# A change to a kernel

A Trainium2 kernel in Tile for eight cores. Each change is traced through the code before it is run; then its result is given, and at the end why.

## The inputs

From the reference program:

~~~python
D_MODEL = 1024
BATCH = 1
SEQ = 512
DEPTH = 1
N_HEADS_NSA = 8
HEAD_DIM = 64
N_KV_GROUPS = 2
HPG = N_HEADS_NSA // N_KV_GROUPS
CMP_BLOCK = 32
CMP_STRIDE = 16
CMP_HIDDEN = 128
SEL_BLOCK = 64
N_SELECT = 16
WINDOW = 512
Q_BLOCK = 128
NSA_W = N_HEADS_NSA * HEAD_DIM
GMLP_WIDTH = 512
GMLP_GROUPS = 4
GMLP_CHUNK = 128
GMLP_GROUP_DIM = GMLP_WIDTH // GMLP_GROUPS
MEM_TOKENS = 256
MEM_HEADS = 4
MEM_HEAD_DIM = 128
MEM_W = MEM_HEADS * MEM_HEAD_DIM
D_FF = -(-8 * D_MODEL // (3 * 256)) * 256
KV_W = 2 * N_KV_GROUPS * HEAD_DIM
GATE_W = 3 * N_HEADS_NSA
IN_W = NSA_W + 3 * KV_W + 2 * GMLP_WIDTH + GATE_W
SPLITS = [NSA_W, NSA_W + KV_W, NSA_W + 2 * KV_W, NSA_W + 3 * KV_W, NSA_W + 3 * KV_W + 2 * GMLP_WIDTH]
EPS = 1e-6
NEG = -1e30
FORCE_SCORE = 1e6
kernel_name = "nsa_gmlp_griffin_gated_hybrid"
~~~

The reference program's inputs, by name, type and shape, before any split over the cores:

~~~text
x: bfloat16 [1, 512, 1024]
mem: bfloat16 [1, 256, 1024]
norm_mix: bfloat16 [1, 1024]
w_in: bfloat16 [1, 1024, 2328]
w_cmp_k1: bfloat16 [1, 2048, 128]
w_cmp_k2: bfloat16 [1, 128, 64]
w_cmp_v1: bfloat16 [1, 2048, 128]
w_cmp_v2: bfloat16 [1, 128, 64]
pe_cmp_k: bfloat16 [1, 32, 64]
pe_cmp_v: bfloat16 [1, 32, 64]
ln_sgu: bfloat16 [1, 512]
w_spatial: bfloat16 [1, 4, 128, 128]
b_spatial: bfloat16 [1, 4, 128]
w_proj_a: bfloat16 [1, 512, 1024]
w_proj_b: bfloat16 [1, 512, 1024]
w_merge: bfloat16 [1, 1024, 2048]
b_merge: bfloat16 [1, 2048]
w_out: bfloat16 [1, 1024, 1024]
norm_mem_q: bfloat16 [1, 1024]
norm_mem_kv: bfloat16 [1, 1024]
w_mq: bfloat16 [1, 1024, 512]
w_mkv: bfloat16 [1, 1024, 1024]
w_mo: bfloat16 [1, 512, 1024]
norm_ffn: bfloat16 [1, 1024]
w_gate_up: bfloat16 [1, 1024, 5632]
w_down: bfloat16 [1, 2816, 1024]
norm_final: bfloat16 [1024]
~~~

## The kernel

This version passes the check below.

~~~python
import numpy as np
from concourse import mybir
import concourse.bass as bass
BF = mybir.dt.bfloat16
F32 = mybir.dt.float32
HF = mybir.dt.float16
ACT = mybir.ActivationFunctionType
ALU = mybir.AluOpType
AX = mybir.AxisListType
ENG = mybir.EngineType
GROUPS = [list(range(8))]
ALL8 = ("core_a", "core_b", "hbm")
PAIR4 = ("core_a", "core_b")
QUAD = ("core_b", "hbm")
EPS = 1e-6
NEG = -1e30
def input_shard_spec():
    return {
        "x": (None, ALL8, None),
        "mem": (None, ALL8, None),
        "w_merge": (None, None, ALL8),
        "b_merge": (None, ALL8),
        "w_mkv": (None, None, ALL8),
        "ln_sgu": (None, ALL8),
        "w_spatial": (None, PAIR4, None, None),
        "b_spatial": (None, PAIR4, None),
        "w_cmp_k1": (None, QUAD, None),
        "w_cmp_v1": (None, QUAD, None),
        "pe_cmp_k": (None, QUAD, None),
        "pe_cmp_v": (None, QUAD, None),
    }
def exchange(tc, stream, out_ap, in_ap, *, repeat=None, rearrange=None):
    with tc.collective(replica_groups=GROUPS, shared_outs=[out_ap], sems=1, stream=stream) as cc:
        (recv,) = cc.sems
        kw = {"repeat": repeat} if repeat else {"rearrange": rearrange}
        inc = cc.remote_dma_broadcast_einops(out_ap, in_ap, remote_sem=recv, **kw)
        cc.wait_inc(recv, inc, acquire=[out_ap])
        return cc.last_trigger
def kernel(tc, ins, outs):
    nc = tc.nc
    out = outs[0]
    with tc.sbuf_pool(name="sb", bufs=1) as sb, tc.sbuf_pool(name="rot", bufs=2) as rot, \
            tc.psum_pool(name="ps", bufs=6) as ps, tc.psum_pool(name="pa", bufs=1) as pa:
        with tc.manual_schedule(engines={ENG.PE, ENG.DVE, ENG.Activation, ENG.SP}):
            body(tc, nc, ins, out, sb, rot, ps, pa)
def body(tc, nc, ins, out, sb, rot, ps, pa):
    V, S, P, T = nc.vector, nc.scalar, nc.gpsimd, nc.tensor
    def pst(shape, dtype=F32, tag="ps"):
        return ps.tile(shape, dtype, tag=tag, name=tag)
    SYNC = mybir.DependencyInfo(mybir.DependencyClass.Sync, mybir.DependencyReason.DATA)
    paced = []
    def load(dst, src, gate=None, pace=4):
        ld = nc.sync.dma_start(out=dst, in_=src)
        deps = ([paced[-pace]] if len(paced) >= pace else []) + ([gate] if gate is not None else [])
        for d in deps:
            tc.add_manual_dep(ld.ins, d.ins.name, SYNC, reason="paced load")
        paced.append(ld)
        return ld
    def small(dst, src):
        with nc.allow_non_contiguous_dma(reason="a few values"):
            return nc.sync.dma_start(out=dst, in_=src)
    def kp(ap):
        return ap.rearrange("(k p) n -> p k n", p=128)
    xm = sb.tile([96, 1024], BF, name="xm")
    nc.sync.dma_start(out=xm[0:64], in_=ins["x"][0])
    nc.sync.dma_start(out=xm[64:96], in_=ins["mem"][0])
    g_in = sb.tile([128, 16], BF, name="g_in")
    zb = sb.tile([128, 512], BF, name="zb")
    V.memset(zb[:], 0.0)
    warm = sb.tile([128, 4], F32, name="warm")
    S.activation(out=warm[:, 2:3], in_=zb[:, 0:1], func=ACT.Square)
    with nc.allow_non_contiguous_dma(reason="a few values per partition"):
        for c0, nm in ((0, "norm_mix"), (8, "norm_mem_kv")):
            nc.scalar.dma_start(out=g_in[:, c0:c0 + 8], in_=ins[nm][0].rearrange("(p k) -> p k", k=8))
    w1 = sb.tile([128, 8, 128], BF, name="w1")
    nc.sync.dma_start(out=w1[0:64], in_=ins["w_cmp_k1"][0].rearrange("(j d) h -> d j h", d=64))
    wm = sb.tile([128, 8, 256], BF, name="wm", tag="wm")
    wmv = ins["w_merge"][0].rearrange("(p k) n -> p k n", k=8)
    nc.scalar.dma_start(out=wm[:, 0:4], in_=wmv[:, 0:4])
    pid = nc.sync.partition_id()
    vpid = nc.vector.partition_id()
    grp = pid >> 2
    win = ins["w_in"][0].rearrange("(p k) n -> p k n", k=8)
    def cols(o, n):
        return win[:, :, bass.ds(o, n)]
    wA = sb.tile([128, 8, 2, 64], BF, name="wA")
    wB = sb.tile([128, 8, 2, 64], BF, name="wB")
    wC = sb.tile([128, 8, 2, 64], BF, name="wC")
    wS = sb.tile([128, 8, 68], BF, name="wS")
    wV = sb.tile([128, 8, 2, 64], BF, name="wV")
    for j in range(2):
        nc.sync.dma_start(out=wA[:, :, j, :], in_=cols(512 + 128 * j + grp * 64, 64))
    for j in range(2):
        nc.sync.dma_start(out=wC[:, :, j, :], in_=cols(1280 * j + pid * 64, 64))
    slope = 2.0 ** -(np.arange(8) + 1.0)
    bias_rows = nc.inline_tensor(
        (slope[:, None] * np.concatenate([np.arange(512), 16 * np.arange(32) + 31])[None, :]).astype(np.float16)[:, None, :],
        name="bias_rows")
    kT = sb.tile([65, 2, 512], HF, name="kT", tag="kT")
    kcmp = sb.tile([65, 31], HF, name="kcmp")
    for a in range(2):
        small(kT[64:65, a], bias_rows[bass.ds(pid, 1), :, 0:512].rearrange("a p c -> (a p) c"))
    small(kcmp[64:65], bias_rows[bass.ds(pid, 1), :, 512:543].rearrange("a p c -> (a p) c"))
    rowp = sb.tile([8, 128], BF, name="rowp")
    small(rowp[:, 0:64], ins["pe_cmp_k"][0])
    small(rowp[:, 64:128], ins["pe_cmp_v"][0])
    rows = sb.tile([18, 128], BF, name="rows")
    small(rows[0:2, :], ins["b_merge"][0].rearrange("(a b) -> a b", b=128))
    for r0, nm in ((2, "norm_mem_q"), (10, "norm_ffn")):
        small(rows[r0:r0 + 8, :], ins[nm][0].rearrange("(a b) -> a b", b=128))
    ident = sb.tile([128, 128], BF, name="ident")
    P.memset(ident[:], 0.0)
    P.affine_select(out=ident[:], in_=ident[:], compare_op=ALU.not_equal, fill=1.0, base=0,
                    pattern=[[-1, 128]], channel_multiplier=1)
    neghalf = sb.tile([128, 4], F32, name="neghalf")
    V.memset(neghalf[:], -0.5)
    idh = sb.tile([128, 128], HF, name="idh")
    V.tensor_copy(out=idh[:], in_=ident[:])
    pz = pa.tile([128, 512], F32, name="poT")
    def keep_warm(n, w=512):
        for _ in range(n):
            T.matmul(pz[:, 0:w], lhsT=zb[:, 0:128], rhs=zb[:, 0:w], start=True, stop=True, skip_group_check=True)
    keep_warm(6)
    def rstd_into(dst, ssum):
        P.tensor_tensor(out=dst, in0=ssum, in1=neghalf[0:dst.shape[0], 0:1], op=ALU.pow)
    ss = sb.tile([96, 2], F32, name="ss")
    rs = sb.tile([96, 1], F32, name="rs")
    xn = sb.tile([96, 1024], HF, name="xn")
    junk = sb.tile([96, 512], BF, name="junk")
    junkv = sb.tile([96, 512], BF, name="junkv")
    S.activation(out=junk[:], in_=xm[:, 0:512], func=ACT.Square, accum_out=ss[:, 0:1])
    V.tensor_tensor_reduce(out=junkv[:], in0=xm[:, 512:1024], in1=xm[:, 512:1024], scale=1.0, scalar=0.0,
                           op0=ALU.mult, op1=ALU.add, accum_out=ss[:, 1:2])
    V.scalar_tensor_tensor(out=ss[:, 0:1], in0=ss[:, 0:1], scalar=1024 * EPS, in1=ss[:, 1:2], op0=ALU.add, op1=ALU.add)
    rstd_into(rs[:], ss[:, 0:1])
    keep_warm(2, 256)
    V.tensor_scalar(out=xn[:, 0:704], in0=xm[:, 0:704], scalar1=rs[:], scalar2=32.0, op0=ALU.mult, op1=ALU.mult)
    V.tensor_scalar(out=xn[:, 704:1024], in0=xm[:, 704:1024], scalar1=rs[:], scalar2=32.0, op0=ALU.mult, op1=ALU.mult)
    xnv = xn[:].rearrange("p (a k) -> p k a", k=8)
    xg = sb.tile([128, 8, 64], HF, name="xg")
    mg_in = sb.tile([128, 8, 32], HF, name="mg_in")
    xall = sb.tile([128, 2, 8, 4, 64], HF, name="xall", tag="xall")
    mall = sb.tile([128, 8, 8, 32], HF, name="mall", tag="mall")
    pxt = []
    for half in range(2):
        pt = pst([128, 4, 96], HF)
        for k in range(4):
            T.transpose(pt[:, k], xnv[:, 4 * half + k], idh[0:96, 0:96])
        ks = slice(4 * half, 4 * half + 4)
        xg_done = V.tensor_tensor(out=xg[:, ks], in0=pt[:, :, 0:64], in1=g_in[:, ks].unsqueeze(2).broadcast_to([128, 4, 64]), op=ALU.mult)
        exchange(tc, f"x{half}", xall[:, half].rearrange("p r k t -> p r (k t)"), xg[:, ks].rearrange("p k t -> p (k t)"),
                 repeat="R p f -> S p R f")
        pxt.append(pt)
    keep_warm(5)
    mraw = sb.tile([128, 8, 32], HF, name="mraw")
    for half in range(2):
        S.copy(out=mraw[:, 4 * half:4 * half + 4], in_=pxt[half][:, :, 64:96])
    S.activation(out=warm[:, 3:4], in_=zb[:, 0:1], func=ACT.Gelu_apprx_tanh)
    pairm = sb.tile([128, 128], F32, name="pairm")
    P.memset(pairm[:], 0.0)
    for b in (0, 64, -64):
        P.affine_select(out=pairm[:], in_=pairm[:], compare_op=ALU.not_equal, fill=1.0, base=b,
                        pattern=[[-1, 128]], channel_multiplier=1)
    maskb = sb.tile([128, 128], BF, name="maskb")
    P.memset(maskb[:], 0.0)
    P.affine_select(out=maskb[:], in_=maskb[:], compare_op=ALU.is_ge, fill=NEG, base=0,
                    pattern=[[-1, 128]], channel_multiplier=1)
    cmask = sb.tile([128, 4, 31], BF, name="cmask")
    P.memset(cmask[:], 0.0)
    P.affine_select(out=cmask[:], in_=cmask[:], compare_op=ALU.is_ge, fill=NEG, base=-31,
                    pattern=[[128, 4], [-16, 31]], channel_multiplier=1)
    valid = sb.tile([128, 4], F32, name="valid")
    P.memset(valid[:], 1.0)
    P.affine_select(out=valid[:], in_=valid[:], compare_op=ALU.is_ge, fill=0.0, base=-31,
                    pattern=[[128, 4]], channel_multiplier=1)
    ones = sb.tile([128, 1], BF, name="ones")
    V.memset(ones[:], 1.0)
    onesf = sb.tile([64, 128], F32, name="onesf")
    V.memset(onesf[:], 1.0)
    qT = sb.tile([65, 512], HF, name="qT")
    V.memset(qT[64:65, :], 1.0)
    def columns(rowtile, n, name):
        p = pst([128, 64], BF)
        T.transpose(p[:, 0:n], rowtile[:], ident[0:n, 0:n])
        c = sb.tile([128, n], F32, name=name)
        V.tensor_copy(out=c[:], in_=p[:, 0:n])
        return c
    def xk(k):
        return xall[:, k // 4, :, k % 4, :]
    load(w1[64:128], ins["w_cmp_v1"][0].rearrange("(j d) h -> d j h", d=64), gate=xg_done)
    for j in range(2):
        load(wB[:, :, j, :], cols(768 + 256 * j + grp * 64, 64))
    load(wS[:, :, 0:64], cols(1792 + pid * 64, 64))
    small(wS[:, :, 64:67], cols(2304 + pid * 3, 3))
    w2 = sb.tile([128, 2, 64], BF, name="w2")
    small(w2[:, 0], ins["w_cmp_k2"][0])
    small(w2[:, 1], ins["w_cmp_v2"][0])
    for j in range(2):
        load(wV[:, :, j, :], cols(896 + 256 * j + grp * 64, 64))
    wmkv = sb.tile([128, 8, 128], BF, name="wmkv", tag="wmkv")
    load(wmkv[:], ins["w_mkv"][0].rearrange("(p k) n -> p k n", k=8))
    load(wm[:, 4:8], wmv[:, 4:8])
    wsp = sb.tile([128, 128], BF, name="wsp")
    small(wsp[:], ins["w_spatial"][0, 0])
    bsp = sb.tile([128, 128], BF, name="bsp")
    lng = sb.tile([128, 1], BF, name="lng")
    small(bsp[64:128], ins["b_spatial"][0, 0:1].broadcast_to([64, 128]))
    small(lng[64:128], ins["ln_sgu"][0].rearrange("(p c) -> p c", c=1))
    bsph = sb.tile([128, 128], BF, name="bsph")
    lngh = sb.tile([128, 1], F32, name="lngh")
    wab = sb.tile([128, 8, 1024], BF, name="wab")
    def load_wab(h, gate=None):
        for rh in range(2):
            for q, nm in ((0, "w_proj_a"), (64, "w_proj_b")):
                load(wab[q:q + 64, 4 * rh:4 * rh + 4, 512 * h:512 * h + 512],
                     ins[nm][0].rearrange("(r d) n -> d r n", d=64)[:, 4 * rh:4 * rh + 4, 512 * h:512 * h + 512],
                     gate=gate if rh == 0 and q == 0 else None)
    load_wab(0)
    wo = sb.tile([128, 8, 1024], BF, name="wo")
    wov = kp(ins["w_out"][0])
    load_wab(1)
    for k in range(8):
        load(wo[:, k:k + 1], wov[:, k:k + 1])
    wmo = sb.tile([128, 4, 1024], BF, name="wmo")
    for k in range(2):
        load(wmo[:, k:k + 1], kp(ins["w_mo"][0])[:, k:k + 1])
    def proj_half(p, lhs, half):
        for k in range(4 * half, 4 * half + 4):
            T.matmul(p[:].rearrange("p (r t) -> p r t", r=8), lhsT=lhs(k), rhs=xk(k), start=k == 0, stop=k == 7)
    csc = sb.tile([64, 1], F32, name="csc")
    V.tensor_scalar(out=csc[:], in0=rs[0:64], scalar1=32.0, scalar2=1.0, op0=ALU.mult, op1=ALU.min)
    dgc = sb.tile([64, 64], F32, name="dgc")
    V.tensor_scalar(out=dgc[:], in0=ident[0:64, 0:64], scalar1=csc[:], scalar2=None, op0=ALU.mult)
    pcb = pst([128, 68])
    T.matmul(pcb[:, 0:64], lhsT=onesf[:], rhs=dgc[:], start=True, stop=True)
    T.matmul(pcb[:, 64:65], lhsT=pairm[0:64], rhs=csc[:], start=True, stop=True, skip_group_check=True)
    gc = sb.tile([128, 8, 64], F32, name="gc", tag="gc")
    cb = sb.tile([128, 64], F32, name="cb")
    V.tensor_copy(out=cb[:], in_=pcb[:, 0:64])
    csi = sb.tile([128, 1], F32, name="csi")
    V.reciprocal(out=csi[:], in_=pcb[:, 64:65])
    V.tensor_scalar(out=csi[:], in0=csi[:], scalar1=32.0 * 128 ** -0.5, scalar2=None, op0=ALU.mult)
    pA, pC = pst([128, 512]), pst([128, 512])
    for half in range(2):
        proj_half(pA, lambda k: wA[:, k], half)
        proj_half(pC, lambda k: wC[:, k], half)
        if half == 0:
            peT = columns(rowp, 8, "peT")
            rcol = columns(rows, 18, "rcol")
            g_mq, g_ffn = rcol[:, 2:10], rcol[:, 10:18]
            b_mg = sb.tile([128, 2], F32, name="b_mg")
            V.tensor_scalar(out=b_mg[:], in0=rcol[:, 0:2], scalar1=0.5, scalar2=None, op0=ALU.mult)
    kc = sb.tile([128, 8, 31], HF, name="kc")
    V.tensor_tensor(out=kc[:], in0=pA[:].rearrange("p (n h j) -> p h j n", j=8, h=2)[:, bass.ds(vpid & 1, 1), :, bass.ds((vpid >> 1) & 1, 31)].rearrange("p h j n -> p (h j) n"),
                    in1=peT[:].unsqueeze(2).broadcast_to([128, 8, 31]), op=ALU.add)
    V.tensor_scalar(out=qT[0:64], in0=pC[0:64], scalar1=0.125, scalar2=None, op0=ALU.mult)
    part = sb.tile([128, 2, 31], F32, name="part")
    ph1 = [pst([128, 31]), pst([128, 31])]
    for j in range(8):
        for b in range(2):
            T.matmul(ph1[b][:], lhsT=w1[64 * b:64 * b + 64, j], rhs=kc[64 * b:64 * b + 64, j], start=j == 0, stop=j == 7)
    V.tensor_copy(out=part[:, 0], in_=ph1[0][:])
    S.copy(out=part[:, 1], in_=ph1[1][:])
    partall = sb.tile([128, 8, 62], F32, name="partall")
    exchange(tc, "cmp", partall[:], part[:].rearrange("p a b -> p (a b)"), repeat="R p f -> S p R f")
    uT = sb.tile([128, 512], HF, name="uT")
    S.activation(out=uT[64:128], in_=pC[64:128], func=ACT.Gelu_apprx_tanh)
    S.activation(out=warm[64:128, 0:1], in_=uT[64:128, 0:1], func=ACT.Exp)
    pB = pst([128, 512])
    proj_half(pB, lambda k: wB[:, k], 0)
    proj_half(pB, lambda k: wB[:, k], 1)
    kt_done = V.tensor_copy(out=kT[0:64, 0], in_=pB[0:64])
    S.copy(out=kT[0:64, 1], in_=pB[64:128])
    vtok = sb.tile([128, 4, 128], HF, name="vtok")
    gate = sb.tile([128, 4, 3], F32, name="gate")
    gv = sb.tile([128, 4, 64], F32, name="gv")
    stat = sb.tile([128, 2, 4], F32, name="stat")
    g2t = sb.tile([128, 4, 64], F32, name="g2t")
    gj = sb.tile([128, 4, 64], F32, name="gj")
    def tok_mm(pt, w, n):
        for i in range(4):
            for k in range(8):
                for b in range(2):
                    T.matmul(pt[64 * b:64 * b + 64, i, 0:n], lhsT=xall[:, k // 4, 2 * i + b, k % 4, :], rhs=w(k),
                             start=k == 0, stop=k == 7, skip_group_check=True)
    ptS = pst([128, 4, 68])
    ptV = pa.tile([128, 4, 128], F32, name="poT")
    def sgu_square():
        S.activation(out=g2t[:], in_=ptS[:, :, 0:64], func=ACT.Square)
        S.activation(out=gate[:], in_=ptS[:, :, 64:67], func=ACT.Tanh, scale=0.5)
    def sgu_cubic():
        V.scalar_tensor_tensor(out=g2t[:], in0=g2t[:], scalar=1 / 0.044715, in1=ptS[:, :, 0:64], op0=ALU.add, op1=ALU.mult)
    def sgu_tanh():
        S.activation(out=g2t[:], in_=g2t[:], func=ACT.Tanh, scale=0.7978845608028654 * 0.044715)
    def sgu_gelu():
        for i in range(4):
            V.scalar_tensor_tensor(out=gv[:, i], in0=g2t[:, i], scalar=1.0, in1=ptS[:, i, 0:64], op0=ALU.add, op1=ALU.mult,
                                   accum_out=stat[:, 0, i:i + 1])
    def sgu_squares():
        S.activation(out=gj[:], in_=gv[:], func=ACT.Square, scale=512 ** -0.5)
    def sgu_sums():
        V.reduce_sum(out=stat[:, 1], in_=gj[:], axis=AX.X)
    lsum = sb.tile([128, 4, 3], F32, name="lsum")
    negm = sb.tile([128, 4, 2], F32, name="negm")
    PT = sb.tile([128, 2, 4, 512], HF, name="PT", tag="PT")
    co = sb.tile([128, 4, 3], F32, name="co")
    probs = {}
    spt = {}
    def scores(i):
        w = 128 * i + 128
        if i < 2:
            both = pst([128, 2, 256])
        for a in range(2):
            pS = spt[i, a] = both[:, a] if i < 2 else pst([128, 512])[:]
            q = qT[:, 128 * i:128 * i + 128]
            if i:
                T.matmul(pS[:, 0:w - 128], lhsT=q, rhs=kT[:, a, 0:w - 128], start=True, stop=True, skip_group_check=True)
            T.matmul(pS[:, w - 128:w], lhsT=q, rhs=kT[:, a, w - 128:w], start=True, stop=False, skip_group_check=True)
            T.matmul(pS[:, w - 128:w], lhsT=ident[:], rhs=maskb[:], start=False, stop=True, skip_group_check=True)
        if i < 2:
            spt[i] = both
    def smax(i):
        w = 128 * i + 128
        if i < 2:
            V.reduce_max(out=negm[:, i], in_=spt[i][:, :, 0:w], axis=AX.X, negate=True)
        else:
            for a in range(2):
                V.reduce_max(out=negm[:, i, a:a + 1], in_=spt[i, a][:, 0:w], axis=AX.X, negate=True)
    def sexp(i):
        w = 128 * i + 128
        for a in range(2):
            pp = rot.tile([128, 512], HF, tag=f"pp{a}", name=f"pp{a}")
            S.activation(out=pp[:, 0:w], in_=spt[i, a][:, 0:w], func=ACT.Exp, bias=negm[:, i, a:a + 1],
                         accum_out=lsum[:, i, 1 + a:2 + a])
            probs[i, a] = pp
    diag = {}
    def weights(i0, i1):
        V.reciprocal(out=co[:, i0:i1, 1:3], in_=lsum[:, i0:i1, 1:3])
        V.scalar_tensor_tensor(out=co[:, i0:i1, 1:3], in0=gate[:, i0:i1, 1:3], scalar=1.0, in1=co[:, i0:i1, 1:3], op0=ALU.add, op1=ALU.mult)
    def diagonals(i):
        if i > 1:
            weights(i, i + 1)
        for a in range(2):
            dg = rot.tile([128, 128], HF, tag=f"dg{a}", name=f"dg{a}")
            V.tensor_scalar(out=dg[:], in0=idh[:], scalar1=co[:, i, 1 + a:2 + a], scalar2=0.5, op0=ALU.mult, op1=ALU.mult)
            diag[i, a] = dg
    pts_ = {}
    def transposed(i):
        if i < 2:
            both = pst([128, 2, 2, 128])
            pts_[i] = both
        for a in range(2):
            pT = pts_[i, a] = both[:, a] if i < 2 else pst([128, 4, 128])[:]
            for kt in range(i + 1):
                T.matmul(pT[:, kt], lhsT=probs[i, a][:, 128 * kt:128 * kt + 128], rhs=diag[i, a][:], start=True, stop=True,
                         skip_group_check=True)
    def tcopy(i, a, eng):
        if i < 2:
            eng(out=PT[:, :, 0:i + 1, 128 * i:128 * i + 128], in_=pts_[i][:, :, 0:i + 1])
        else:
            eng(out=PT[:, a, 0:i + 1, 128 * i:128 * i + 128], in_=pts_[i, a][:, 0:i + 1])
    def values(i):
        for a in range(2):
            for kt in range(i + 1):
                T.matmul(poT[0:64, 128 * i:128 * i + 128], lhsT=vtok[:, kt, 64 * a:64 * a + 64],
                         rhs=PT[:, a, kt, 128 * i:128 * i + 128], start=i == 3 and a == 0 and kt == 0, stop=False,
                         skip_group_check=True)
    mg = sb.tile([128, 2, 512], HF, name="mg", tag="mg")
    mgall = sb.tile([128, 8, 2, 64], HF, name="mgall")
    pmerge = {}
    def merge(j, half):
        if half == 0:
            pmerge[j] = pa.tile([128, 512], F32, name="ph")
        proj_half(pmerge[j], lambda k: wm[:, k, 128 * j:128 * j + 128], half)
    def merge_gate(j):
        return S.activation(out=mg[:, j], in_=pmerge[j][:], func=ACT.Tanh, scale=0.5, bias=b_mg[:, j:j + 1])
    xh = sb.tile([128, 2, 31], F32, name="xh")
    x2 = sb.tile([128, 2, 31], F32, name="x2")
    h1 = sb.tile([128, 2, 31], HF, name="h1")
    vcmp = sb.tile([31, 64], HF, name="vcmp")
    sc = sb.tile([128, 4, 31], F32, name="sc")
    cm = sb.tile([128, 4], F32, name="cm")
    pcmp = sb.tile([128, 4, 31], F32, name="pcmp")
    pcmpb = sb.tile([128, 4, 31], HF, name="pcmpb")
    wsT = sb.tile([128, 128], BF, name="wsT")
    tot = sb.tile([128, 2, 4], F32, name="tot")
    var = sb.tile([128, 4], F32, name="var")
    vrs = sb.tile([128, 4], F32, name="vrs")
    cg = sb.tile([128, 4], F32, name="cg")
    statall = sb.tile([128, 8, 8], F32, name="statall")
    vln = sb.tile([128, 4, 64], HF, name="vln")
    comb = sb.tile([128, 512], HF, name="comb")
    sg = sb.tile([128, 512], HF, name="sg")
    tok_mm(ptS, lambda k: wS[:, k, 0:67], 67)
    scores(3)
    scores(2)
    tok_mm(ptV, lambda k: wV[:, k], 128)
    sgu_square()
    V.reduce_sum(out=xh[:].rearrange("p a b -> p (a b)"),
                 in_=partall[:, bass.ds(vpid & 4, 4)].rearrange("p r f -> p f r"), axis=AX.X)
    V.tensor_tensor(out=x2[:], in0=xh[:], in1=xh[:], op=ALU.mult)
    smax(3)
    V.scalar_tensor_tensor(out=x2[:], in0=x2[:], scalar=1 / 0.044715, in1=xh[:], op0=ALU.add, op1=ALU.mult)
    sgu_cubic()
    sexp(3)
    S.activation(out=x2[:], in_=x2[:], func=ACT.Tanh, scale=0.7978845608028654 * 0.044715)
    sgu_tanh()
    smax(2)
    mg_mul = P.tensor_tensor(out=mg_in[:], in0=mraw[:], in1=g_in[:, 8:16].unsqueeze(2).broadcast_to([128, 8, 32]), op=ALU.mult)
    tc.add_manual_dep(mg_mul.ins, kt_done.ins.name, SYNC, reason="after the key weights")
    exchange(tc, "mem", mall[:].rearrange("p r k t -> p r (k t)"), mg_in[:].rearrange("p k t -> p (k t)"),
             repeat="R p f -> S p R f")
    merge(0, 0)
    V.scalar_tensor_tensor(out=h1[:], in0=x2[:], scalar=1.0, in1=xh[:], op0=ALU.add, op1=ALU.mult)
    diagonals(3)
    sgu_gelu()
    pk2 = pst([128, 95])
    T.matmul(pk2[0:64, 0:31], lhsT=w2[:, 0], rhs=h1[:, 0], start=True, stop=True)
    T.matmul(pk2[0:31, 31:95], lhsT=h1[:, 1], rhs=w2[:, 1], start=True, stop=True, skip_group_check=True)
    transposed(3)
    sexp(2)
    sgu_squares()
    V.tensor_scalar(out=kcmp[0:64], in0=pk2[0:64, 0:31], scalar1=0.5, scalar2=None, op0=ALU.mult)
    S.activation(out=vcmp[:], in_=pk2[0:31, 31:95], func=ACT.Copy, scale=0.5)
    S.copy(out=vtok[:], in_=ptV[:])
    scores(1)
    scores(0)
    pw = pst([128, 128], BF)
    T.transpose(pw[:], wsp[:], ident[:])
    S.copy(out=wsT[:], in_=pw[:])
    P.affine_select(out=wsT[:], in_=wsT[:], compare_op=ALU.is_ge, fill=0.0, base=0,
                    pattern=[[1, 128]], channel_multiplier=-1)
    pcs = pst([128, 4, 32])
    for i in range(4):
        T.matmul(pcs[:, i, 0:31], lhsT=qT[:, 128 * i:128 * i + 128], rhs=kcmp[:], start=i == 0, stop=False, skip_group_check=True)
        T.matmul(pcs[:, i, 0:31], lhsT=ident[:], rhs=cmask[:, i], start=False, stop=i == 3, skip_group_check=True)
    diagonals(2)
    smax(1)
    transposed(2)
    smax(0)
    tcopy(3, 0, V.tensor_copy)
    tcopy(3, 1, S.copy)
    sexp(1)
    sexp(0)
    sgu_sums()
    exchange(tc, "stat", statall[:], stat[:].rearrange("p a b -> p (a b)"), repeat="R p f -> S p R f")
    merge(0, 1)
    V.reduce_max(out=cm[:], in_=pcs[:, :, 0:31], axis=AX.X)
    V.tensor_tensor(out=sc[:], in0=pcs[:, :, 0:31], in1=cm[:].unsqueeze(2).broadcast_to([128, 4, 31]), op=ALU.subtract)
    S.activation(out=pcmp[:], in_=sc[:], func=ACT.Exp)
    weights(0, 2)
    diagonals(1)
    diagonals(0)
    tcopy(2, 0, V.tensor_copy)
    tcopy(2, 1, S.copy)
    merge_gate(0)
    poT = pa.tile([128, 512], F32, name="poT")
    values(3)
    transposed(1)
    transposed(0)
    V.reduce_sum(out=tot[:].rearrange("p a b -> p (a b)"), in_=statall[:].rearrange("p r f -> p f r"), axis=AX.X)
    V.reduce_sum(out=lsum[:, :, 0], in_=pcmp[:], axis=AX.X)
    V.tensor_scalar(out=tot[:, 0], in0=tot[:, 0], scalar1=1.0 / 512, scalar2=None, op0=ALU.mult)
    V.scalar_tensor_tensor(out=cg[:], in0=gate[:, :, 0], scalar=1.0, in1=valid[:], op0=ALU.add, op1=ALU.mult)
    V.tensor_tensor(out=var[:], in0=tot[:, 0], in1=tot[:, 0], op=ALU.mult)
    V.tensor_scalar(out=co[:, :, 0], in0=lsum[:, :, 0], scalar1=1e-30, scalar2=2.0, op0=ALU.max, op1=ALU.mult)
    V.tensor_tensor(out=var[:], in0=tot[:, 1], in1=var[:], op=ALU.subtract)
    V.reciprocal(out=co[:, :, 0], in_=co[:, :, 0])
    V.tensor_scalar(out=var[:], in0=var[:], scalar1=0.0, scalar2=4 * EPS, op0=ALU.max, op1=ALU.add)
    V.tensor_tensor(out=co[:, :, 0], in0=co[:, :, 0], in1=cg[:], op=ALU.mult)
    vrs_done = P.tensor_tensor(out=vrs[:], in0=var[:], in1=neghalf[:], op=ALU.pow)
    V.tensor_tensor(out=pcmpb[:], in0=pcmp[:], in1=co[:, :, 0].unsqueeze(2).broadcast_to([128, 4, 31]), op=ALU.mult)
    tcopy(1, 0, V.tensor_copy)
    values(2)
    merge(1, 0)
    pcT = pst([31, 512], HF)
    for i in range(4):
        T.transpose(pcT[:, 128 * i:128 * i + 128], pcmpb[:, i], idh[:])
    tcopy(0, 0, S.copy)
    PcT = sb.tile([31, 512], HF, name="PcT")
    S.copy(out=PcT[:], in_=pcT[:])
    V.tensor_scalar(out=bsph[64:128], in0=bsp[64:128], scalar1=0.5, scalar2=None, op0=ALU.mult)
    V.tensor_scalar(out=lngh[64:128], in0=lng[64:128], scalar1=0.5, scalar2=None, op0=ALU.mult)
    for i in range(4):
        V.tensor_scalar(out=vln[:, i], in0=gv[:, i], scalar1=tot[:, 0, i:i + 1], scalar2=vrs[:, i:i + 1],
                        op0=ALU.subtract, op1=ALU.mult)
    values(1)
    values(0)
    T.matmul(poT[0:64, :], lhsT=vcmp[:], rhs=PcT[:], start=False, stop=True, skip_group_check=True)
    S.activation(out=comb[0:64], in_=poT[0:64], func=ACT.Copy, scale=0.5)
    psg = pst([128, 512])
    for i in range(4):
        T.matmul(psg[64:128, 128 * i:128 * i + 128], lhsT=vln[:, i], rhs=wsT[:], start=True, stop=True)
    V.scalar_tensor_tensor(out=sg[64:128].rearrange("p (c t) -> p c t", c=4),
                           in0=psg[64:128].rearrange("p (c t) -> p c t", c=4), scalar=lngh[64:128],
                           in1=bsph[64:128].unsqueeze(1).broadcast_to([64, 4, 128]), op0=ALU.mult, op1=ALU.add)
    comb_done = V.tensor_tensor(out=comb[64:128], in0=sg[64:128], in1=uT[64:128], op=ALU.mult)
    merge(1, 1)
    gate_done = merge_gate(1)
    tc.add_manual_dep(gate_done.ins, vrs_done.ins.name, SYNC, reason="pool order")
    pmk = pst([128, 256])
    for k in range(8):
        T.matmul(pmk[:].rearrange("p (r t) -> p r t", r=8), lhsT=wmkv[:, k], rhs=mall[:, :, k, :], start=k == 0, stop=k == 7)
    mkv = sb.tile([128, 256], HF, name="mkv")
    mkvall = sb.tile([128, 8, 256], HF, name="mkvall", tag="mall")
    S.copy(out=mkv[:], in_=pmk[:])
    gfin32 = sb.tile([128, 512], F32, name="gfin32", tag="kT")
    oall = sb.tile([128, 8, 64], HF, name="oall")
    comb_sent = exchange(tc, "comb", oall[:], comb[:], rearrange="R p (S t) -> S p R t")
    exchange(tc, "mg", mgall[:], mg[:], rearrange="R p j (S t) -> S p R j t")
    exchange(tc, "mkv", mkvall[:], mkv[:], repeat="R p f -> S p R f")
    P.tensor_tensor(out=gc[:], in0=g_mq.unsqueeze(2).broadcast_to([128, 8, 64]),
                    in1=cb[:].unsqueeze(1).broadcast_to([128, 8, 64]), op=ALU.mult)
    wmq = sb.tile([128, 8, 512], BF, name="wmq", tag="PT")
    for h in range(4):
        load(wmq[:, 2 * h:2 * h + 2], kp(ins["w_mq"][0])[:, 2 * h:2 * h + 2], gate=comb_sent if h == 0 else None)
    for k in range(2, 4):
        load(wmo[:, k:k + 1], kp(ins["w_mo"][0])[:, k:k + 1])
    gu = sb.tile([128, 8, 2, 352], BF, name="gu")
    guv = kp(ins["w_gate_up"][0])
    for h in range(2):
        for j in range(2):
            load(gu[:, 4 * h:4 * h + 4, j, :], guv[:, 4 * h:4 * h + 4, bass.ds(2816 * j + pid * 352, 352)])
    gfin = sb.tile([128, 512], BF, name="gfin")
    for h in range(2):
        small(gfin[64 * h:64 * h + 64], ins["norm_final"][512 * h:512 * h + 512].rearrange("(a b) -> a b", a=1).broadcast_to([64, 512]))
    pwait = pst([128, 512])
    phs = [pa.tile([128, 4, 64], F32, name=n) for n in ("ph", "poT")]
    def ph(m):
        return phs[m // 4][:, m % 4]
    for _ in range(8):
        T.matmul(pwait[:, 0:128], lhsT=zb[:, 0:128], rhs=zb[:, 0:128], start=True, stop=True, skip_group_check=True)
    for m in range(8):
        T.matmul(ph(m), lhsT=xm[0:64, 128 * m:128 * m + 128], rhs=ident[0:64, 0:64], start=m % 4 == 0, stop=False,
                 skip_group_check=True)
    wd = sb.tile([128, 2, 8, 1024], BF, name="wd")
    wd2 = sb.tile([96, 8, 1024], BF, name="wd2", tag="xall2")
    wdv = ins["w_down"][0].rearrange("(r f) n -> f r n", r=8)
    def load_down(f, gates):
        for r in range(8):
            c0, cn = 128 * f, (128, 128, 96)[f]
            dst = wd[:, f, r] if f < 2 else wd2[:, r]
            load(dst, wdv[c0:c0 + cn, r], gate=gates.get((f, r)))
    mix = sb.tile([128, 8, 64], HF, name="mix")
    mgv = mgall[:].rearrange("p r j t -> p (r j) t")
    for half in range(2):
        ms = slice(4 * half, 4 * half + 4)
        ppa, ppb = pst([128, 4, 64]), pst([128, 4, 64])
        for m in range(4):
            mc = slice(512 * half + 128 * m, 512 * half + 128 * m + 128)
            for r in range(8):
                T.matmul(ppa[:, m], lhsT=wab[0:64, r, mc], rhs=oall[0:64, r], start=r == 0, stop=r == 7)
                T.matmul(ppb[:, m], lhsT=wab[64:128, r, mc], rhs=oall[64:128, r], start=r == 0, stop=r == 7)
        mxa = rot.tile([128, 4, 64], HF, tag="mxa", name="mxa")
        mxb = rot.tile([128, 4, 64], HF, tag="mxb", name="mxb")
        V.scalar_tensor_tensor(out=mxa[:], in0=mgv[:, 4 * half:4 * half + 4], scalar=1.0, in1=ppa[:], op0=ALU.add, op1=ALU.mult)
        V.scalar_tensor_tensor(out=mxb[:], in0=mgv[:, 8 + 4 * half:12 + 4 * half], scalar=1.0, in1=ppb[:], op0=ALU.add, op1=ALU.mult)
        V.tensor_tensor(out=mix[:, ms], in0=mxa[:], in1=mxb[:], op=ALU.add)
    hb = sb.tile([128, 8, 64], HF, name="hb")
    hsq = sb.tile([128, 8, 64], BF, name="hsq")
    for k in range(4):
        for m in range(8):
            T.matmul(ph(m), lhsT=wo[:, k, 128 * m:128 * m + 128], rhs=mix[:, k], start=False, stop=False, skip_group_check=True)
    for half in range(2):
        ms = slice(4 * half, 4 * half + 4)
        for m in range(4 * half, 4 * half + 4):
            for k in range(4, 8):
                T.matmul(ph(m), lhsT=wo[:, k, 128 * m:128 * m + 128], rhs=mix[:, k], start=False, stop=False, skip_group_check=True)
        V.tensor_tensor(out=hb[:, ms], in0=phs[half][:], in1=gc[:, ms], op=ALU.mult)
        S.activation(out=hsq[:, ms], in_=phs[half][:], func=ACT.Square)
    vmem = sb.tile([128, 2, 4, 128], HF, name="vmem", tag="wmkv")
    for nt in range(2):
        pv = pst([128, 4, 128], HF)
        for h in range(4):
            T.transpose(pv[:, h], mkvall[:, 4 + h, 128 * nt:128 * nt + 128], idh[:])
        (S.copy, V.tensor_copy)[nt](out=vmem[:, nt], in_=pv[:])
    phq = pst([128, 4, 64])
    pss = pst([128, 1])
    for half in range(2):
        for h in range(4):
            for k in range(4 * half, 4 * half + 4):
                T.matmul(phq[:, h], lhsT=wmq[:, k, 128 * h:128 * h + 128], rhs=hb[:, k], start=h == 0 and k == 0, stop=k == 7,
                         skip_group_check=True)
    hq = sb.tile([128, 4, 64], HF, name="hq")
    for s in range(2):
        (V.tensor_copy, S.copy)[s](out=hq[:, 2 * s:2 * s + 2], in_=phq[:, 2 * s:2 * s + 2])
    for k in range(8):
        for b in range(2):
            T.matmul(pss[64 * b:64 * b + 64], lhsT=hsq[:, k], rhs=ones[:], start=k == 0, stop=k == 7, skip_group_check=True)
    hrs = sb.tile([128, 1], F32, name="hrs")
    hsum = sb.tile([128, 1], F32, name="hsum")
    V.tensor_scalar(out=hsum[:], in0=pss[:], scalar1=1024 * EPS, scalar2=None, op0=ALU.add)
    rstd_into(hrs[:], hsum[:])
    psc = [pst([128, 256]), pst([128, 256])]
    for s in range(2):
        for b in range(2):
            h = 2 * s + b
            T.matmul(psc[s][64 * b:64 * b + 64], lhsT=hq[:, h], rhs=mkvall[:, h], start=True, stop=True, skip_group_check=True)
    pidle = pst([128, 128])
    for _ in range(12):
        T.matmul(pidle[:], lhsT=zb[:, 0:128], rhs=zb[:, 0:128], start=True, stop=True, skip_group_check=True)
    mm = sb.tile([128, 2], F32, name="mm")
    for s in range(2):
        V.reduce_max(out=mm[:, s:s + 1], in_=psc[s][:], axis=AX.X, negate=True)
    V.tensor_scalar(out=hrs[:], in0=hrs[:], scalar1=csi[:], scalar2=None, op0=ALU.mult)
    V.tensor_scalar(out=mm[:], in0=mm[:], scalar1=hrs[:], scalar2=None, op0=ALU.mult)
    pm_ = sb.tile([128, 2, 256], HF, name="pmem")
    ml = sb.tile([128, 2], F32, name="ml")
    PmT = sb.tile([128, 2, 2, 128], HF, name="PmT")
    pmT = [pst([128, 2, 128]), pst([128, 2, 128])]
    for s in range(2):
        S.activation(out=pm_[:, s], in_=psc[s][:], func=ACT.Exp, scale=hrs[:], bias=mm[:, s:s + 1], accum_out=ml[:, s:s + 1])
    for s in range(2):
        V.reciprocal(out=ml[:, s:s + 1], in_=ml[:, s:s + 1])
        dm = rot.tile([128, 128], HF, tag=f"dg{s}", name=f"dm{s}")
        V.tensor_scalar(out=dm[:], in0=idh[:], scalar1=ml[:, s:s + 1], scalar2=None, op0=ALU.mult)
        for nt in range(2):
            T.matmul(pmT[s][:, nt], lhsT=pm_[:, s, 128 * nt:128 * nt + 128], rhs=dm[:], start=True, stop=True)
    V.tensor_copy(out=PmT[:, 0], in_=pmT[0][:])
    S.copy(out=PmT[:, 1], in_=pmT[1][:])
    S.activation(out=warm[:, 1:2], in_=ml[:, 0:1], func=ACT.Silu)
    om = sb.tile([128, 4, 64], HF, name="om")
    pmo = [pst([128, 2, 64]), pst([128, 2, 64])]
    for h in range(4):
        s, b = h // 2, h % 2
        for nt in range(2):
            T.matmul(pmo[s][:, b], lhsT=vmem[:, nt, h], rhs=PmT[:, s, nt, 64 * b:64 * b + 64], start=nt == 0, stop=nt == 1)
        if b:
            V.tensor_copy(out=om[:, 2 * s:2 * s + 2], in_=pmo[s][:])
    h2g = sb.tile([128, 8, 64], BF, name="h2g")
    h2b = sb.tile([128, 8, 64], BF, name="h2b")
    hsq2 = sb.tile([128, 8, 64], BF, name="hsq2")
    hall = sb.tile([128, 2, 8, 256], BF, name="hall", tag="xall")
    for half in range(2):
        ms = slice(4 * half, 4 * half + 4)
        for m in range(4 * half, 4 * half + 4):
            for k in range(4):
                T.matmul(ph(m), lhsT=wmo[:, k, 128 * m:128 * m + 128], rhs=om[:, k], start=False, stop=k == 3,
                         skip_group_check=True)
        h2_done = V.tensor_tensor(out=h2g[:, ms], in0=phs[half][:], in1=g_ffn[:, ms].unsqueeze(2).broadcast_to([128, 4, 64]), op=ALU.mult)
        h2_sent = exchange(tc, f"h2{half}", hall[:, half], h2g[:, ms].rearrange("p m t -> p (m t)"), repeat="R p f -> S p R f")
        S.activation(out=hsq2[:, ms], in_=phs[half][:], func=ACT.Square)
    for half in range(2):
        S.copy(out=h2b[:, 4 * half:4 * half + 4], in_=phs[half][:])
    pss2 = pst([128, 128])
    pwarm = pst([128, 512])
    for _ in range(4):
        T.matmul(pwarm[:, 0:256], lhsT=zb[:, 0:128], rhs=zb[:, 0:256], start=True, stop=True, skip_group_check=True)
    for k in range(8):
        T.matmul(pss2[0:64, 0:1], lhsT=hsq2[:, k], rhs=ones[:], start=k == 0, stop=k == 7)
    frs = sb.tile([64, 1], F32, name="frs")
    fsum = sb.tile([64, 1], F32, name="fsum")
    V.tensor_scalar(out=fsum[:], in0=pss2[0:64, 0:1], scalar1=1024 * EPS, scalar2=None, op0=ALU.add)
    rstd_into(frs[:], fsum[:])
    dgf = sb.tile([64, 64], F32, name="dgf")
    V.tensor_scalar(out=dgf[:], in0=ident[0:64, 0:64], scalar1=frs[:], scalar2=32.0, op0=ALU.mult, op1=ALU.mult)
    for _ in range(3):
        T.matmul(pwarm[:, 0:256], lhsT=zb[:, 0:128], rhs=zb[:, 0:256], start=True, stop=True, skip_group_check=True)
    act = [sb.tile([128, 512], BF, name=f"act{f}") for f in range(3)]
    aall = sb.tile([128, 3, 8, 64], BF, name="aall", tag="wm")
    tiles = ((0, 128), (128, 128), (256, 96))
    def gate_up(p, f, j, half):
        c0, cn = tiles[f]
        for k in range(4 * half, 4 * half + 4):
            T.matmul(p[0:cn].rearrange("p (r t) -> p r t", r=8), lhsT=gu[:, k, j, c0:c0 + cn],
                     rhs=hall[:, half, :, 64 * (k % 4):64 * (k % 4) + 64], start=k == 0, stop=k == 7)
    V.tensor_scalar(out=gfin32[:], in0=gfin[:], scalar1=32.0, scalar2=None, op0=ALU.mult)
    pgu = {0: (pst([128, 512]), pst([128, 512]))}
    gate_up(pgu[0][0], 0, 0, 0)
    T.matmul(pss2[:, 64:128], lhsT=onesf[:], rhs=dgf[:], start=True, stop=True, skip_group_check=True)
    rb = sb.tile([128, 64], F32, name="rb")
    V.tensor_copy(out=rb[:], in_=pss2[:, 64:128])
    rball = sb.tile([128, 8, 64], F32, name="rball")
    rb_sent = exchange(tc, "rb", rball[:], rb[:], repeat="R p f -> S p R f")
    for f in range(3):
        load_down(f, {(0, 4): h2_sent, (0, 7): rb_sent})
    rbv = rball[:].rearrange("p r t -> p (r t)")
    gate_up(pgu[0][1], 0, 1, 0)
    gate_up(pgu[0][0], 0, 0, 1)
    gate_up(pgu[0][1], 0, 1, 1)
    pf = [pa.tile([128, 256], F32, name=n) for n in ("ph", "poT")]
    def residual():
        for c in range(2):
            for q in range(2):
                for hf in range(2):
                    T.matmul(pf[c][64 * hf:64 * hf + 64, 128 * q:128 * q + 128], lhsT=h2b[:, 4 * hf + 2 * c + q], rhs=ident[:],
                             start=q == 0, stop=False, skip_group_check=True)
    def down(f, r, c):
        cn = tiles[f][1]
        w = wd[:, f, r] if f < 2 else wd2[:, r]
        for hf in range(2):
            o = 512 * hf + 256 * c
            T.matmul(pf[c][64 * hf:64 * hf + 64], lhsT=aall[0:cn, f, r], rhs=w[:, o:o + 256],
                     start=False, stop=f == 2 and r == 7, skip_group_check=True)
    for f, (c0, cn) in enumerate(tiles):
        if f:
            pgu[f] = (pst([128, 512]), pst([128, 512]))
            for j in range(2):
                for half in range(2):
                    gate_up(pgu[f][j], f, j, half)
        g2 = rot.tile([128, 512], F32, tag="g2", name="g2")
        V.tensor_tensor(out=g2[0:cn], in0=pgu[f][0][0:cn], in1=rbv[0:cn], op=ALU.mult)
        sl = rot.tile([128, 512], HF, tag="sl", name="sl")
        S.activation(out=sl[0:cn], in_=g2[0:cn], func=ACT.Silu)
        up = rot.tile([128, 512], HF, tag="up", name="up")
        V.tensor_tensor(out=up[0:cn], in0=pgu[f][1][0:cn], in1=rbv[0:cn], op=ALU.mult)
        V.tensor_tensor(out=act[f][0:cn], in0=up[0:cn], in1=sl[0:cn], op=ALU.mult)
        exchange(tc, f"act{f}", aall[0:cn, f], act[f][0:cn], rearrange="R p (S t) -> S p R t")
    residual()
    for f in range(2):
        for r in range(8):
            for c in range(2):
                down(f, r, c)
    for c in range(2):
        for r in range(8):
            down(2, r, c)
    fss = sb.tile([128, 2], F32, name="fss")
    fj = sb.tile([128, 512], BF, name="fj")
    for c in range(2):
        S.activation(out=fj[:, 256 * c:256 * c + 256], in_=pf[c][:], func=ACT.Square, accum_out=fss[:, c:c + 1])
    pfs = pst([128, 1])
    for c in range(2):
        T.matmul(pfs[:], lhsT=pairm[:], rhs=fss[:, c:c + 1], start=c == 0, stop=c == 1)
    fr = sb.tile([128, 1], F32, name="fr")
    fsm = sb.tile([128, 1], F32, name="fsm")
    V.tensor_scalar(out=fsm[:], in0=pfs[:], scalar1=1024 * EPS, scalar2=None, op0=ALU.add)
    rstd_into(fr[:], fsm[:])
    fin = sb.tile([128, 2, 256], BF, name="fin")
    fall = sb.tile([128, 2, 8, 256], BF, name="fall", tag="PT")
    outv = out[0].rearrange("(r t) (h c n) -> h c t r n", t=64, h=2, c=2)
    for c in range(2):
        V.scalar_tensor_tensor(out=fin[:, c], in0=pf[c][:], scalar=fr[:], in1=gfin32[:, 256 * c:256 * c + 256],
                               op0=ALU.mult, op1=ALU.mult)
        exchange(tc, f"fin{c}", fall[:, c], fin[:, c], repeat="R p f -> S p R f")
        for h in range(2):
            nc.sync.dma_start(out=outv[h, c], in_=fall[64 * h:64 * h + 64, c])
~~~

## The check

Each version is built for the chip and then run in the instruction-level simulator with its race detector on. The run must end, and the outputs must be finite and agree with the reference within bounds. A version can fail by a data race, a semaphore race, a deadlock, NaN or inf, wrong values, a read of memory that it has not written, or a refusal by the build. The simulator fills memory that was never written with NaN and refuses most reads of bytes that still belong to an earlier tile. Tile gives a tile its slot at its first write; tiles of one tag take their slots in the order in which the code first writes them, while other ready work may be reordered; a deadlock over slots is found when the kernel is built.

## Change 1, to the kernel above

~~~diff
--- before.py
+++ after.py
@@ -1,6 +1,8 @@
 import numpy as np
 from concourse import mybir
 import concourse.bass as bass
+from concourse.libnrt import PhysicalAddress
+from concourse.replica_groups import get_dma_mask_from_physical, logical_to_physical_core_id
 BF = mybir.dt.bfloat16
 F32 = mybir.dt.float32
 HF = mybir.dt.float16
@@ -731,6 +733,18 @@
     for c in range(2):
         V.scalar_tensor_tensor(out=fin[:, c], in0=pf[c][:], scalar=fr[:], in1=gfin32[:, 256 * c:256 * c + 256],
                                op0=ALU.mult, op1=ALU.mult)
-        exchange(tc, f"fin{c}", fall[:, c], fin[:, c], repeat="R p f -> S p R f")
+    with tc.collective(replica_groups=GROUPS, shared_outs=[fall[:]], sems=2, stream="fin") as cc:
+        for arm in tc.SwitchCoreId([ENG.Pool], n=128):
+            rank = arm.logical % 8
+            chip = [logical_to_physical_core_id(arm.logical - rank + r, arm.node_id_4) for r in range(8)]
+            root = PhysicalAddress.from_phys(chip[0])
+            for c in range(2):
+                cc.remote_dma(fall[:, c, rank], fin[:, c], remote_sem=cc.sems[c], pid=root.pnc, routing_id=root.rid,
+                              dma_engine_mask=get_dma_mask_from_physical(arm.pa.phys, chip[0]))
+            if rank == 0:
+                total = sum(bin(get_dma_mask_from_physical(p, chip[0])).count("1") for p in chip)
+                for c in range(2):
+                    cc.wait_inc(cc.sems[c], total, acquire=[fall[:, c]])
+    for c in range(2):
         for h in range(2):
-            nc.sync.dma_start(out=outv[h, c], in_=fall[64 * h:64 * h + 64, c])
+            (nc.sync, nc.scalar)[h].dma_start(out=outv[h, c], in_=fall[64 * h:64 * h + 64, c])
~~~

### Trace

1. The hunks in order.
   - Imports: `PhysicalAddress`, `get_dma_mask_from_physical`, `logical_to_physical_core_id`.
   - Tail loop: the `fin{c}` exchanges on streams `fin0` and `fin1` go. The loop now holds only the `V.scalar_tensor_tensor` writes of `fin[:, 0]` and `fin[:, 1]`.
   - New collective, stream `fin`, two semaphores, `shared_outs=[fall[:]]`. A Pool `SwitchCoreId` has 128 arms, each with two `remote_dma` calls from `fin[:, c]` to `fall[:, c, rank]`. A `wait_inc` pair sits under `if rank == 0`.
   - Stores: a separate loop over `c` and `h`, with `h=0` on SP and `h=1` on the Activation queue. Both read `fall[64*h:64*h+64, c]`.

2. Names and shapes. `arm.logical % 8` gives `rank` 0 to 7. For logical 0, `chip` is cores 0..7; for logical 11, rank is 3 and `11 - 3 + r` gives 8..15; for logical 127, rank is 7 and the list is 120..127. So `chip[0]` is always the first core of the group of eight. `fall` is `[128, 2, 8, 256]`, so `fall[:, c, rank]` is [128, 256], the same shape as `fin[:, c]`. Both are BF, so no cast is needed. The removed rule `R p f -> S p R f` placed source R at slot R, and `rank` takes that place. The layout agrees with `outv`, whose `r` is the token block of 64. The imports supply all three names before use.

3. Is `fin` complete before it is sent? Each half is written by a Vector op, and both are traced before the collective. `remote_dma` names `fin[:, c]` as its source, so the write-then-read dependency is recorded on that tile. Moving the send behind both halves costs overlap, not order. `fr` and `gfin32` are read as before.

4. Semaphore arithmetic on the root. For each `c`, every one of eight ranks sends one DMA with mask `get_dma_mask_from_physical(arm.pa.phys, chip[0])`. The root computes `total` as the sum of the popcounts of that function over the eight entries of `chip`, its own included. Sender r's mask is the r-th term if `arm.pa.phys` equals `chip[r]`, which the names and the rank construction give. The two values of `c` use `cc.sems[0]` and `cc.sems[1]`, so increments of one half cannot fill the wait for the other. The Trainium skill's DMA page says that each participating engine posts its own increment after its data, and that only the full count means everything landed. The wait asks for the full popcount sum. Whether `remote_dma` posts exactly one increment per mask bit is not printed; nothing printed contradicts it.

5. Can the sends overwrite something live on the root? `fall` has tag `PT`. The chain there is `PT`, then `wmq`, then `fall`. Sizes per partition: `PT` is 2*4*512*2 = 8192 bytes, `wmq` is 8*512*2 = 8192, `fall` is 2*8*256*2 = 8192. The last readers of `wmq` are the `phq` matmuls, long before. The collective declares `shared_outs=[fall[:]]`, just as `exchange` declares its `out_ap`, so the peers' writes go through the same readiness protocol. By data flow too, every rank needs the root's act2 contribution before its final down products can end, and the root sends that only after its `phq` work. This place closes.

6. Pool work beside the switch. The preceding Pool op on this path is `rstd_into(fr[:], fsm[:])`, which feeds `fin` through `fr`; it precedes the switch in data order. Pool touches no PSUM in the new code. The store on `nc.scalar` is a plain bf16 DMA from SBUF to DRAM, legal from the Activation queue. It follows the `Square` activations there, and nothing later on Activation must release the senders, so no cycle appears.

7. What do the stores wait for on the root? On rank 0 the arm has `cc.wait_inc(cc.sems[c], total, acquire=[fall[:, c]])`. After both waits `fall` holds 8 blocks per half. The store for `c=0, h=0` reads partitions 0..63, all eight `r`; `c=1, h=1` reads 64..127. Every byte read has been written by some rank. The root's output is complete.

8. What do the stores read on ranks 1 to 7? The removed exchange broadcast `fin[:, c]` into every core's `fall` and called `cc.wait_inc(recv, inc, acquire=[out_ap])` on every core. With the removal both the data and that wait go for the non-root cores. In the arm for rank 3, the two `remote_dma` calls carry `pid=root.pnc, routing_id=root.rid`: the named slice `fall[:, c, 3]` is in the root's SBUF, not in core 3's. No sender ever targets core 3, since every arm uses `root`. The `wait_inc` is skipped there by `if rank == 0`.

9. Is there a line that keeps rank 3 from storing? The final loops are outside the switch and have no test of `pid`, `rank` or `arm`:
   `(nc.sync, nc.scalar)[h].dma_start(out=outv[h, c], in_=fall[64 * h:64 * h + 64, c])`.
   All eight cores execute all four stores. On core 3 the first reads partitions 0..63, 8 blocks of 256 bf16 values in half 0. None of these bytes was written as `fall` on that core. They were last written locally as `wmq`, by the four `load(wmq[:, 2 * h:2 * h + 2], ...)` calls, whose 8192 bytes share the slot. Even the core's own contribution at index 3 went to the root, with no local copy.

10. Could that read be harmless? If only the root's `out` is compared, the values stored by the other seven do not matter for the comparison. The read itself still occurs: bytes under a new tile that still hold an earlier tile's contents. The check refuses such a read irrespective of whether the result is compared. If the other outputs are compared as well, they hold weights or poison rather than the result, but the read is met first. Naming `fall[:]` in `shared_outs` may satisfy build-time bookkeeping, yet it writes no bytes on core 3.

11. A data race on non-root `fall`? No send lands in those bytes, and the `wmq` loads that wrote them are ordered ahead by Tile's slot reuse, so there is no unordered pair. A hang? Non-root cores wait for nothing in the new collective, and the root's count can be met by eight senders.

12. Weighing. Shapes, routing and the root's wait agree on the printed lines. The one fault that holds on every schedule is on ranks 1 to 7: the gather fills only the root's `fall`, while the unconditional stores read it on every core. The forecast is a refused read of bytes that still belong to `wmq`. The main uncertainty is whether the simulator treats the declared shared output as taken over on cores where no data arrives; then, if only the root's output is compared, the version would pass.

Verdict before the run: it reads memory that it has not written, or goes out of bounds (chance of passing: 33 in 100).

### Result

The version read memory that it had not written, or went out of bounds.

~~~text
concourse.bass_interp.WorkerFailure: Worker process crashed during simulation: 2 (exit code 1), 3 (exit code 1), 4 (exit code 1), 5 (exit code 1), 6 (exit code 1), 7 (exit code 1), 8 (exit code 1)
Worker 2 raised RuntimeError: Attempt to read data for sbuf tensor fall_1481 (id: 163) accessed memory that's potentially conflicting with
- wmq_784 (line 516, id: 113)
(The other workers' errors are in this exception's `raised`, and on stderr.)
~~~

## Trying a fix

Steps 8 to 10 found it: `fall_1481` (id 163) is read on workers 2 to 8, the seven non-root cores, over `wmq_784` (id 113, line 516). Only rank 0 gathers, so this repair confines the stores there; a second switch keeps both queues.

~~~diff
--- before.py
+++ after.py
@@ -746,5 +746,7 @@
                 for c in range(2):
                     cc.wait_inc(cc.sems[c], total, acquire=[fall[:, c]])
-    for c in range(2):
-        for h in range(2):
-            (nc.sync, nc.scalar)[h].dma_start(out=outv[h, c], in_=fall[64 * h:64 * h + 64, c])
+    for arm in tc.SwitchCoreId([ENG.SP, ENG.Activation], n=128):
+        if arm.logical % 8 == 0:
+            for c in range(2):
+                for h in range(2):
+                    (nc.sync, nc.scalar)[h].dma_start(out=outv[h, c], in_=fall[64 * h:64 * h + 64, c])
~~~

Only the root now reads `fall`, and its stores wait for the full counts through `acquire=[fall[:, c]]`; the other cores keep their sends and read nothing. New risks are a switch over two manually scheduled engines, its empty arms on ranks 1 to 7, and `out` left unwritten there, which fails if the comparison covers every core. The read fault itself is closed, so the odds are about even. Chance of passing: 54 in 100.

The patched version passed the check.

The pass confirms that the read on the seven non-root cores was the fault, and that a switch over SP and Activation with empty arms builds; the patched version was not run on a chip. It cures: only rank 0 now reads `fall`, and both store queues stay. What it gives up is the store on ranks 1 to 7, whose own `out` stays unwritten. The printed code shows no other reader of `fall`.

## Why change 1 failed

The deciding rule is the check's own: it refuses most reads of bytes that still belong to an earlier tile, these stores' among them, whether or not the value read is compared. Declaring `shared_outs=[fall[:]]` writes nothing on a core to which no sender points. Before the change, `repeat="R p f -> S p R f"` filled `fall` on every core, and each core waited for its own count.

On a chip the seven cores would store stale `wmq` bytes into their own `out`, while the first core's `out` would not be touched by this fault (not run).

The trace in hindsight. Steps 8 and 9 decided it, and they hold.

One statement is false. Step 11: "Non-root cores wait for nothing in the new collective". The stores after the join wait for the largest total over the arms, and the join pads the other cores up to it. No hang follows, so its conclusion stands.

Step 4 left open whether there is one increment per mask bit. The patched version ends with the root's stores behind that count, which is consistent with it but does not prove the arithmetic. Step 5's shared readiness was also an assumption. Its sizes of 8192 bytes recount correctly.

The first run settles the doubt in step 12: a declared shared output is not taken over on a core where no data arrives. The patched version passes with no store of `out` on ranks 1 to 7, which indicates that the check does not need the output of those cores.

To carry over. When a broadcast becomes a gather to one core, list every later reader of the destination on the other cores, and check that each either is skipped there or reads bytes that have been written on that core under the new tile, by the core itself or by a sender that targets it.
